# A change to a kernel

A Trainium2 kernel in Tile. Each change is traced through the code before it is run; then its result is given, and at the end why.

## The inputs

From the reference program:

~~~python
D_MODEL = 1024
BATCH = 1
SEQ = 1024
DEPTH = 1
D_MIX = D_MODEL
D_SSM = D_MIX // 2
D_CONV = D_MIX - D_SSM
SSM_GROUP = 16
N_SSM_GROUPS = D_SSM // SSM_GROUP
SSM_STATE = 64
CONV_HEADS = 8
CONV_WIDTH = 3
D_FF = ((8 * D_MODEL // 3 + 127) // 128) * 128
FFN_CONV_WIDTH = 3
N_MOD = 6
D_IN_PROJ = D_SSM + 3 * D_CONV
EPS = 1e-6
DT_MIN = 1e-3
DT_MAX = 1e-1
LAMBDA_RE_MAX = -1e-4
kernel_name = 'hymba_s5_shortconv_convffn_adaln'
_first_inputs = setup_inputs
~~~

The reference program's inputs, by name, type and shape:

~~~text
x: float32 [1, 1024, 1024]
c: float32 [1, 1024]
w_ada: float32 [1, 1024, 6144]
b_ada: float32 [1, 6144]
g_pre_mix: float32 [1, 1024]
g_post_mix: float32 [1, 1024]
w_in: float32 [1, 1024, 2048]
ssm_lam_re: float32 [1, 32, 64]
ssm_lam_im: float32 [1, 32, 64]
ssm_log_step: float32 [1, 32]
ssm_b_re: float32 [1, 32, 64, 16]
ssm_b_im: float32 [1, 32, 64, 16]
ssm_c_re: float32 [1, 32, 16, 64]
ssm_c_im: float32 [1, 32, 16, 64]
ssm_d: float32 [1, 512]
glu_w: float32 [1, 512, 512]
glu_b: float32 [1, 512]
g_out_ssm: float32 [1, 512]
conv_w: float32 [1, 3, 512]
g_out_conv: float32 [1, 512]
w_out: float32 [1, 1024, 1024]
g_pre_ffn: float32 [1, 1024]
g_post_ffn: float32 [1, 1024]
w_up: float32 [1, 1024, 5632]
ffn_conv_w: float32 [1, 3, 5632]
w_down: float32 [1, 2816, 1024]
~~~

## The kernel

This version passes the check below. Parts that the changes do not touch are left out, as marked.

~~~python
import math
from contextlib import ExitStack
import numpy as np
import concourse.bass as bass
import concourse.tile as tile
from concourse import mybir
from concourse._compat import with_exitstack
F32 = mybir.dt.float32
F32R = mybir.dt.float32r
I32 = mybir.dt.int32
AF = mybir.ActivationFunctionType
ALU = mybir.AluOpType
ADD, SUB, MUL = ALU.add, ALU.subtract, ALU.mult
P = 128
D = 1024
T = 1024
KD = D // P
DFF = 2816
NFF = DFF // P
H = 512
NT = 4
GRP = 2
EPS = 1e-6
_VC = {}
_n = 0
for _name, _w in (
    ("c", 8), ("b_ada", 48), ("g_pre_mix", 8), ("g_post_mix", 8), ("g_pre_ffn", 8), ("g_post_ffn", 8),
    ("glu_b", 4), ("g_out_ssm", 4), ("g_out_conv", 4), ("conv_w", 12), ("ffn_conv_w", 132),
):
    _VC[_name] = (_n, _n + _w)
    _n += _w
NVEC = _n
_SC = {}
# ... lines 34 to 39 left out
NSSM = _n
_CC = {}
# ... lines 42 to 45 left out
NCON = _n
NKEEP = _CC["exp_a"][0]
def _constants():
    c = np.zeros((P, NCON), np.float32)
    ch = np.arange(P)
    c[:, slice(*_CC["ident"])] = np.eye(P, dtype=np.float32)
    c[:, slice(*_CC["ones"])] = 1.0
    for name, ename, width in (("ind_a", "exp_a", 16), ("ind_b", "exp_b", 64)):
        per = P // width
        ind = np.zeros((P, NT, 32), np.float32)
        for t in range(NT):
            ind[ch, t, t * per + ch // width] = 1.0
        c[:, slice(*_CC[name])] = ind.reshape(P, NT * 32)
        exp = np.zeros((4, 32, NT, P), np.float32)
        exp[:] = ind.transpose(2, 1, 0)[None]
        c[:, slice(*_CC[ename])] = exp.reshape(P, NT * P)
    return c
@with_exitstack
def hybrid_layer(ctx, tc, xT, w_ada0, w_ada1, w_u, w_bcv, w_out, w_up, w_down, glu_w, vec, ssm, con, outT):
    nc = tc.nc
    pe, dve, act, pool = nc.tensor, nc.vector, nc.scalar, nc.gpsimd
    cp = ctx.enter_context(tc.tile_pool(name="const", bufs=1, side="left"))
    wp = ctx.enter_context(tc.tile_pool(name="wraw", bufs=3, side="left"))
    hp = ctx.enter_context(tc.tile_pool(name="whl", bufs=2, side="left"))
    kp2 = ctx.enter_context(tc.tile_pool(name="k2", bufs=50, side="left"))
    pbig = ctx.enter_context(tc.tile_pool(name="pbig", bufs=3, space=bass.MemoryType.PSUM))
    psm = ctx.enter_context(tc.tile_pool(name="psm", bufs=2, space=bass.MemoryType.PSUM))
    mix = ExitStack()
    fp = mix.enter_context(tc.tile_pool(name="k4", bufs=10, side="right"))
    uid = [0]
    def nm(s):
        uid[0] += 1
        return f"{s}_{uid[0]}"
    def big(shape=(P, 1024)):
        return pbig.tile(list(shape), F32, tag="big", name=nm("big"))
    def small(w=512):
        return psm.tile([P, w], F32, tag="sm", name=nm("sm"))
    def f4(s="f"):
        return fp.tile([P, T], F32, tag="f4", name=nm(s))
    def r2(s="r"):
        return kp2.tile([P, H], F32R, tag="k2", name=nm(s))
    def k2(s="t"):
        return kp2.tile([P, H], F32, tag="k2", name=nm(s))
    def raw(s="w"):
        return wp.tile([P, 1024], F32, tag="raw", name=nm(s))
    def load(dst, src):
        nc.sync.dma_start(dst, src)
    def split_w(rw):
        t = hp.tile([P, 2, 1024], F32R, tag="hl", name=nm("hl"))
        act.copy(t[:, 0, :], rw)
        pool.tensor_tensor(t[:, 1, :], rw, t[:, 0, :].bitcast(F32), SUB)
        return t
    def rsqrt(dst, src, inv_n, tmp, eps=EPS):
        v, a = tmp
        dve.tensor_scalar(v, src, inv_n, eps, MUL, ADD)
        dve.tensor_scalar(a.bitcast(I32), v.bitcast(I32), 1, None, ALU.logical_shift_right)
        dve.tensor_scalar(dst.bitcast(I32), a.bitcast(I32), -1, 0x5F375A86, MUL, ADD)
        for _ in range(3):
            dve.tensor_tensor(a, dst, dst, MUL)
            dve.scalar_tensor_tensor(a, a, -0.5, v, MUL, MUL)
            dve.scalar_tensor_tensor(dst, a, 1.5, dst, ADD, MUL)
    ct = cp.tile([P, NKEEP], F32, name="con")
    vt = cp.tile([P, NVEC], F32, name="vec")
    sst = ExitStack()
    sp = sst.enter_context(tc.tile_pool(name="ssm", bufs=1, side="right"))
    st = sp.tile([P, NSSM], F32, name="ssm")
    load(vt, vec)
    load(st, ssm)
    load(ct, con[:, :NKEEP])
    def V(name, i=0):
        lo = _VC[name][0] + i
        return vt[:, lo : lo + 1]
    def C(name, lo=0, hi=None):
        a, b = _CC[name]
        return ct[:, a + lo : (b if hi is None else a + hi)]
    ident = C("ident")
    one = C("ones", 0, 1)
    xk = []
    for k in range(KD):
        t = f4("x")
        load(t, xT[k * P : (k + 1) * P, :])
        xk.append(t)
    ss = None
    for k in range(KD):
        q = f4("sq")
        act.activation(q, xk[k], AF.Square)
        if ss is None:
            ss = q
        else:
            dve.tensor_tensor(ss, ss, q, ADD)
    def token_rstd(sq_sum, blocks):
        s8 = small()
        for b in range(blocks):
            pe.matmul(s8[:, b : b + 1], sq_sum[:, b * P : (b + 1) * P], one, start=True, stop=True)
        n3 = cp.tile([P, 3, 8], F32, tag="nrm", name=nm("nrm"), bufs=3)
        r = n3[:, 0, :blocks]
        rsqrt(r, s8[:, :blocks], 1.0 / D, (n3[:, 1, :blocks], n3[:, 2, :blocks]))
        rb = big() if blocks == 8 else small()
        for b in range(blocks):
            pe.transpose(rb[:, b * P : (b + 1) * P], n3[:, 0, b : b + 1].to_broadcast([P, P]), ident)
        return rb
    cc = cp.tile([P, 8], F32, name="cact")
    act.activation(cc, vt[:, slice(*_VC["c"])], AF.Sigmoid)
    dve.tensor_tensor(cc, cc, vt[:, slice(*_VC["c"])], MUL)
    mod = cp.tile([P, 6, 8], F32, name="mod")
    def ada_steps(m):
        pa = cp.tile([P, 1024], F32, tag="pa", name=nm("pa"), bufs=1)
        for k in range(KD):
            w = raw("wa")
            load(w, w_ada1[m - 2, k])
            if k == 0:
                dve.tensor_scalar(pa, w, cc[:, 0:1], None, MUL)
            else:
                dve.scalar_tensor_tensor(pa, w, cc[:, k : k + 1], pa, MUL, ADD)
            yield
        s8 = small()
        for d in range(8):
            pe.matmul(s8[:, d : d + 1], pa[:, d * P : (d + 1) * P], one, start=True, stop=True)
        dve.tensor_tensor(mod[:, m, :], s8[:, :8], vt[:, _VC["b_ada"][0] + m * 8 : _VC["b_ada"][0] + (m + 1) * 8], ADD)
        yield
    col = cp.tile([P, 4, 8], F32, name="col")
    def scale_col(i, m, g):
        dve.scalar_tensor_tensor(col[:, i, :], mod[:, m, :], 1.0, vt[:, slice(*_VC[g])], ADD, MUL)
    def gate_col(i, m, g):
        dve.tensor_tensor(col[:, i, :], mod[:, m, :], vt[:, slice(*_VC[g])], MUL)
    rb_ps = token_rstd(ss, 8)
    rb = f4("rb")
    act.copy(rb, rb_ps)
    for k in range(KD):
        (dve if k == 0 else pool).tensor_tensor(xk[k], xk[k], rb, MUL)
    hT = [[[None, None], [None, None]] for _ in range(KD)]
    mc = small()
    def make_h(k):
        for m in (1, 0):
            w = raw("wa")
            load(w, w_ada0[k, m])
            pa = cp.tile([P, P], F32, tag="pa0", name=nm("pa"), bufs=2)
            for r in range(KD):
                wr = w[:, r * P : (r + 1) * P]
                if r == 0:
                    dve.tensor_scalar(pa, wr, cc[:, 0:1], None, MUL)
                else:
                    dve.scalar_tensor_tensor(pa, wr, cc[:, r : r + 1], pa, MUL, ADD)
            pe.matmul(mc[:, 2 * k + m : 2 * k + m + 1], pa, one, start=True, stop=True)
        ba = vt[:, _VC["b_ada"][0] : _VC["b_ada"][0] + 16].rearrange("p (m k) -> p m k", m=2)[:, :, k]
        dve.tensor_tensor(mod[:, 0:2, k], mc[:, 2 * k : 2 * k + 2], ba, ADD)
        dve.scalar_tensor_tensor(col[:, 0, k : k + 1], mod[:, 1, k : k + 1], 1.0, V("g_pre_mix", k), ADD, MUL)
        sc, sh = col[:, 0, k : k + 1], mod[:, 0, k : k + 1]
        for hf in range(2):
            sl = slice(hf * H, (hf + 1) * H)
            hh, hl = r2("hh"), r2("hl")
            act.activation(hh, xk[k][:, sl], AF.Identity, bias=sh, scale=sc)
            hT[k][0][hf], hT[k][1][hf] = hh, hl
        dve.tensor_scalar(xk[k], xk[k], sc, sh, MUL, ADD)
        for hf in range(2):
            sl = slice(hf * H, (hf + 1) * H)
            (dve, pool)[hf].tensor_tensor(hT[k][1][hf], xk[k][:, sl], hT[k][0][hf].bitcast(F32), SUB)
    def mm3(outs, wh, wl, xh, xl, start, stop):
        n = len(outs)
        for i in range(n):
            pe.matmul(outs[i], wh, xh[i], start=start, stop=False)
        for i in range(n):
            pe.matmul(outs[i], wh, xl[i], start=False, stop=False)
        for i in range(n):
            pe.matmul(outs[i], wl, xh[i], start=False, stop=stop)
    u_dr = tc.dram_tile([NT, 1024, P], F32, name="u_dr")
    z_dr = tc.dram_tile([NT, 1024, P], F32, name="z_dr")
    k_dr = tc.dram_tile([NT, P, 240], F32, name="k_dr")
    up = [big() for _ in range(3)]
    uh = small()
    uo = [[t[:, :H], t[:, H:]] for t in up] + [[uh]]
    for kk in range(KD // 2):
        w = raw("wu")
        load(w, w_u[kk])
        hl = split_w(w)
        for k2_ in range(2):
            k = kk * 2 + k2_
            make_h(k)
            for c4 in range(NT):
                o = k2_ * H + c4 * P
                n = len(uo[c4])
                mm3(uo[c4], hl[:, 0, o : o + P], hl[:, 1, o : o + P], hT[k][0][:n], hT[k][1][:n], k == 0, k == KD - 1)
    def store_u(c4, t):
        nc.scalar.dma_start(u_dr[c4].rearrange("(ch j) c -> ch (j c)", j=8), t)
    for c4 in range(3):
        t = f4("u")
        act.copy(t, up[c4])
        store_u(c4, t)
    u3 = f4("u")
    act.copy(u3[:, :H], uh)
    w = raw("wu")
    load(w, w_bcv[0])
    hl = split_w(w)
    uh = small()
    for k in range(KD):
        ks = slice(k * P, (k + 1) * P)
        mm3([uh], hl[:, 0, ks], hl[:, 1, ks], hT[k][0][1:], hT[k][1][1:], k == 0, k == KD - 1)
    act.copy(u3[:, H:], uh)
    store_u(3, u3)
    q16 = [P, 16]
    pt_n = [0]
    def pt(w=16):
        pt_n[0] += 1
        return sp.tile([P, w], F32, name=f"pt{pt_n[0]}")
    def S(name):
        return st[:, slice(*_SC[name])]
    def ts(o, a, s1, op1, s2=None, op2=None):
        if s2 is None:
            dve.tensor_scalar(o, a, s1, None, op1)
        else:
            dve.tensor_scalar(o, a, s1, s2, op1, op2)
    def tt(o, a, b, op, eng=None):
        (eng or dve).tensor_tensor(o, a, b, op)
    def stt(o, a, s, b, op0, op1):
        dve.scalar_tensor_tensor(o, a, s, b, op0, op1)
    LN2_HI, LN2_LO = 0.693359375, -2.12194440e-4
    MAGIC = 12582912.0
    tA, tB, tC, tD = pt(), pt(), pt(), pt()
    tI = sp.tile([P, 16], I32, name="ptI")
# ... lines 265 to 298 left out
    sn, cs = pt(), pt()
    ts(sn, tD, 1.0 / math.factorial(13), MUL)
    for n, sg in ((11, -1), (9, 1), (7, -1), (5, 1), (3, -1)):
# ... lines 302 to 304 left out
    for n, sg in ((12, 1), (10, -1), (8, 1), (6, -1), (4, 1), (2, -1)):
# ... lines 306 to 328 left out
    La = sp.tile([P, 2, 16, 9], F32, name="La")
    Ld = sp.tile([P, 2, 16, 8], F32, name="Ld")
# ... lines 331 to 334 left out
    cx = sp.tile([P, 2, 16, 4], F32, name="cx")
# ... lines 336 to 354 left out
    for _ in range(3):
        tt(tA, Rr, Rr, MUL)
        tt(tB, Ri, Ri, MUL)
        stt(Ri, Rr, 2.0, Ri, MUL, MUL)
        tt(Rr, tA, tB, SUB)
    Bb = sp.tile([P, 2, 16, 16], F32, name="Bb")
    Cn = sp.tile([P, 2, 16, 16], F32, name="Cn")
    def tmp():
        return k2("tmp")
    bt = tmp().rearrange("p (i q h) -> p i q h", i=2, q=16)
    Br = S("b_re").rearrange("p (q h) -> p q h", q=16)
    Bi = S("b_im").rearrange("p (q h) -> p q h", q=16)
    Cr = S("c_re").rearrange("p (q h) -> p q h", q=16)
    Ci = S("c_im").rearrange("p (q h) -> p q h", q=16)
    krb = kr.unsqueeze(2).to_broadcast([P, 16, 16])
    kib = ki.unsqueeze(2).to_broadcast([P, 16, 16])
    tt(bt[:, 0], Br, krb, MUL)
    tt(bt[:, 1], Bi, kib, MUL)
    tt(Bb[:, 0], bt[:, 0], bt[:, 1], SUB)
    tt(bt[:, 0], Br, kib, MUL)
    tt(bt[:, 1], Bi, krb, MUL)
    tt(Bb[:, 1], bt[:, 0], bt[:, 1], ADD)
    ts(Cn[:, 0], Cr, -1.0, MUL)
    ts(Cn[:, 1], Ci, -1.0, MUL)
    zs = [[[None, None], [None, None]] for _ in range(NT)]
    def cmul_table(eng, out_r, out_i, ar, ai, br, bi, bin_, brn, shape, n):
        x, y = tmp(), tmp()
        xv = x[:, :n].rearrange("p (q h m) -> p q h m", q=shape[0], h=shape[1])
        yv = y[:, :n].rearrange("p (q h m) -> p q h m", q=shape[0], h=shape[1])
        tt(xv, ar, br, MUL, eng)
        tt(yv, ai, bi, MUL, eng)
        tt(out_r, x[:, :n], y[:, :n], SUB, eng)
        x, y = tmp(), tmp()
        xv = x[:, :n].rearrange("p (q h m) -> p q h m", q=shape[0], h=shape[1])
        yv = y[:, :n].rearrange("p (q h m) -> p q h m", q=shape[0], h=shape[1])
        tt(xv, ar, bin_, MUL, eng)
        tt(yv, ai, brn, MUL, eng)
        tt(out_i, x[:, :n], y[:, :n], ADD, eng)
    def ssm_tables(s):
        q0 = 4 * s
        qs = slice(q0, q0 + 4)
        CL = sp.tile([P, 2, 4, 16, 8], F32, tag="CL", name=nm("CL"), bufs=1)
        sh = [P, 4, 16, 8]
        def m_(x):
            return x[:, qs, :].unsqueeze(2).to_broadcast(sh)
        def h_(x):
            return x[:, qs, :].unsqueeze(3).to_broadcast(sh)
        eng = pool if s == 0 else dve
        cmul_table(
            eng, CL[:, 0].rearrange("p q h m -> p (q h m)"), CL[:, 1].rearrange("p q h m -> p (q h m)"),
            m_(La[:, 0, :, 1:]), m_(La[:, 1, :, 1:]), h_(Cr), h_(Ci), h_(Cn[:, 1]), h_(Cn[:, 0]), (4, 16), 512,
        )
        Bd = k2("Bd")[:, :256].rearrange("p (i q h) -> p i q h", i=2, q=4)
        pool.memset(Bd, 0.0)
        pool.tensor_copy(Bd[0:64, :, :, 0:16], Bb[0:64, :, qs, :])
        pool.tensor_copy(Bd[64:128, :, :, 16:32], Bb[64:128, :, qs, :])
        kp = small(128)
        for q in range(4):
            o = kp[32 * q : 32 * q + 32, :]
            for i, c0 in enumerate((Cr, Cn[:, 1])):
                pe.matmul(o[:, 0:16], Bd[:, i, q, :], c0[:, q0 + q, :], start=i == 0, stop=i == 1)
            for i in range(2):
                pe.matmul(o[:, 16:], Bd[:, i, q, :], CL[:, i, q, :, 0:7].rearrange("p h m -> p m h"), start=i == 0, stop=i == 1)
        K = k2("K")[:, :240]
        pool.memset(K[:, :112], 0.0)
        tt(K[:, 112:128], kp[:, 0:16], S("d")[:, 16 * s : 16 * s + 16], ADD)
        act.copy(K[:, 128:240], kp[:, 16:128])
        nc.scalar.dma_start(k_dr[s], K)
        Tr = sp.tile([P, 8, P], F32, tag="Tr", name=nm("Tr"), bufs=1)
# ... lines 424 to 427 left out
        Tz = sp.tile([P, 8, 16, 8], F32, tag="Tz", name=nm("Tz"), bufs=1)
        act.copy(Tz, Tr.rearrange("p g (j h) -> p g h j", h=16))
        WB = sp.tile([P, 2, 512], F32, tag="WB", name=nm("WB"), bufs=1)
        sh2 = [P, 4, 16, 8]
        def m2(x):
            return x[:, qs, :].unsqueeze(2).to_broadcast(sh2)
        def h2(x):
            return x[:, qs, :].unsqueeze(3).to_broadcast(sh2)
# ... lines 436 to 443 left out
        WBT = sp.tile([P, 1024], F32, tag="WBT", name=nm("WBT"), bufs=1)
        act.copy(WBT, wps)
        Pt = sp.tile([P, 2, 4, P], F32, tag="Pt", name=nm("Pt"), bufs=1)
# ... lines 447 to 459 left out
    def ssm_set(s, tabs):
        q0 = 4 * s
        CL, Tz, WBT, Pt = tabs
        UT = f4("UT")
# ... lines 464 to 487 left out
        St = sp.tile([P, 2, 4, P], F32, tag="St", name=nm("St"), bufs=1)
        pool.memset(St[:, :, :, 0:1], 0.0)
        a3 = a.rearrange("p (q c) -> p q c", c=P)[:, :, : P - 1]
        c3 = c.rearrange("p (q c) -> p q c", c=P)[:, :, : P - 1]
        b, d = tmp()[:, :508].rearrange("p (q c) -> p q c", q=4), tmp()[:, :508].rearrange("p (q c) -> p q c", q=4)
        tt(b, a3, Pt[:, 0, :, : P - 1], MUL)
        tt(d, c3, Pt[:, 1, :, : P - 1], MUL)
        tt(St[:, 0, :, 1:], b, d, SUB)
        b, d = tmp()[:, :508].rearrange("p (q c) -> p q c", q=4), tmp()[:, :508].rearrange("p (q c) -> p q c", q=4)
        tt(b, a3, Pt[:, 1, :, : P - 1], MUL)
        tt(d, c3, Pt[:, 0, :, : P - 1], MUL)
        tt(St[:, 1, :, 1:], b, d, ADD)
        Yp = big()
        for q in range(4):
            for e in range(2):
                g = 2 * q + e
                o = Yp[:, e * H + q * P : e * H + (q + 1) * P]
                pe.matmul(o, Tz[:, g].rearrange("p h j -> p (h j)"), UT[:, g * P : (g + 1) * P], start=True, stop=False)
                r = slice(e * 64, e * 64 + 64)
                pe.matmul(o, CL[r, 0, q].rearrange("p h m -> p (h m)"), St[r, 0, q, :], start=False, stop=False)
                pe.matmul(o, CL[r, 1, q].rearrange("p h m -> p (h m)"), St[r, 1, q, :], start=False, stop=True)
        z2 = f4("z2")
        act.activation(z2, Yp, AF.Square)
        stt(z2, z2, 1.0 / 0.044715, Yp, ADD, MUL)
# ... lines 512 to 519 left out
        for hf in range(2):
            sl = slice(hf * H, (hf + 1) * H)
            a, b = r2("zh"), r2("zl")
            act.copy(a, z[:, sl])
            pool.tensor_tensor(b, z[:, sl], a.bitcast(F32), SUB)
            zs[s][0][hf], zs[s][1][hf] = a, b
    def taps(acc, src, w1, w0):
        stt(acc[:, P:], src[:, : T - P], w1, acc[:, P:], MUL, ADD)
        stt(acc[:, 1:P], src[:, T - P : T - 1], w1, acc[:, 1:P], MUL, ADD)
        stt(acc[:, 2 * P :], src[:, : T - 2 * P], w0, acc[:, 2 * P :], MUL, ADD)
        a2 = acc[:, : 2 * P].rearrange("p (j c) -> p j c", c=P)[:, :, 1:]
        s2 = src[:, T - 2 * P :].rearrange("p (j c) -> p j c", c=P)[:, :, : P - 1]
        stt(a2, s2, w0, a2, MUL, ADD)
    def proj(wsrc):
        w = raw("wb")
        load(w, wsrc)
        hl = split_w(w)
        o = big()
        oo = [o[:, :H], o[:, H:]]
        for k in range(KD):
            ks = slice(k * P, (k + 1) * P)
            mm3(oo, hl[:, 0, ks], hl[:, 1, ks], hT[k][0], hT[k][1], k == 0, k == KD - 1)
        return o
    expr = {}
    ex = f4("ex")
    load(ex, con[:, NKEEP:])
    for i, nme in enumerate(("exp_a", "exp_b")):
        t = sp.tile([P, NT, P], F32R, name="r" + nme)
        act.copy(t, ex[:, i * H : (i + 1) * H].rearrange("p (t c) -> p t c", c=P))
        expr[nme] = t
    def head_stats(sq, stat, ind, c4):
        for hf in range(2):
            pe.matmul(
                stat[32 * hf : 32 * hf + 32, :], C(ind, 32 * c4, 32 * c4 + 32), sq[:, hf * H : (hf + 1) * H],
                start=c4 == 0, stop=c4 == NT - 1,
            )
    def head_rstd(stat, width, eps):
        n3 = [k2("hn")[:64] for _ in range(3)]
        rsqrt(n3[0], stat[:64], 1.0 / width, n3[1:], eps)
        hl = [r2("hr")[:64] for _ in range(2)]
        act.copy(hl[0], n3[0])
        tt(hl[1], n3[0], hl[0].bitcast(F32), SUB)
        return hl
    yT = [[[None, None], [None, None]] for _ in range(KD)]
    def head_apply(y, c4, gcol, hl, ex, slot):
        R = big()
        for hf in range(2):
            rr = slice(32 * hf, 32 * hf + 32)
            for i in range(2):
                pe.matmul(R[:, hf * H : (hf + 1) * H], ex[rr, c4, :], hl[i][rr, :], start=i == 0, stop=i == 1)
        stt(y, y, gcol, R, MUL, MUL)
        for hf in range(2):
            sl = slice(hf * H, (hf + 1) * H)
            a, b = r2("yh"), r2("yl")
            act.copy(a, y[:, sl])
            tt(b, y[:, sl], a.bitcast(F32), SUB)
            yT[slot][0][hf], yT[slot][1][hf] = a, b
    def ada_rest():
        for m in (2, 4, 3, 5):
            yield from ada_steps(m)
    ada = ada_rest()
    yB = [None] * NT
    statB = None
    for c4 in range(NT):
        tabs = ssm_tables(c4)
        ssm_set(c4, tabs)
        cgp = proj(w_bcv[5 + c4])
        p = f4("p")
        act.copy(p, cgp)
        vp = proj(w_bcv[9 + c4])
        tt(p, p, vp, MUL)
        yb = f4("yb")
        act.activation(yb, p, AF.Copy, scale=V("conv_w", 3 * c4 + 2))
        taps(yb, p, V("conv_w", 3 * c4 + 1), V("conv_w", 3 * c4))
        bp = proj(w_bcv[1 + c4])
        tt(yb, yb, bp, MUL)
        yB[c4] = yb
        for _ in range(9):
            next(ada, None)
    gate_col(1, 2, "g_post_mix")
    scale_col(2, 4, "g_pre_ffn")
    gate_col(3, 5, "g_post_ffn")
    statB = small()
    for c4 in range(NT):
        q = f4("sqb")
        act.activation(q, yB[c4], AF.Square)
        head_stats(q, statB, "ind_b", c4)
    hB = head_rstd(statB, 64, EPS)
    zt = [None] * NT
    statA = small()
    gl = None
    for c4 in range(NT):
        if c4 % 2 == 0:
            w = raw("wg")
            load(w, glu_w[c4 // 2])
            gl = split_w(w)
        o = big()
        oo = [o[:, :H], o[:, H:]]
        for k in range(NT):
            ks = slice((c4 % 2) * H + k * P, (c4 % 2) * H + (k + 1) * P)
            mm3(oo, gl[:, 0, ks], gl[:, 1, ks], zs[k][0], zs[k][1], k == 0, k == NT - 1)
        sg = f4("sg")
        act.activation(sg, o, AF.Sigmoid, bias=V("glu_b", c4), scale=0.5)
        ya = f4("ya")
        for hf in range(2):
            pool.tensor_tensor(ya[:, hf * H : (hf + 1) * H], zs[c4][0][hf].bitcast(F32), zs[c4][1][hf].bitcast(F32), ADD)
        tt(ya, ya, sg, MUL)
        zt[c4] = ya
        q = f4("sqa")
        act.activation(q, zt[c4], AF.Square)
        head_stats(q, statA, "ind_a", c4)
    hA = head_rstd(statA, 16, 4.0 * EPS)
    for c4 in range(NT):
        head_apply(yB[c4], c4, V("g_out_conv", c4), hB, expr["exp_b"], 4 + c4)
    for c4 in range(NT):
        head_apply(zt[c4], c4, V("g_out_ssm", c4), hA, expr["exp_a"], c4)
    sst.close()
    wst = ExitStack()
    op = wst.enter_context(tc.tile_pool(name="mixout", bufs=1, side="right", reuse_waits="tile"))
    x2_dr = tc.dram_tile([D, T], F32, name="x2_dr")
    h2 = [[[None, None], [None, None]] for _ in range(KD)]
    corder = [4, 5, 6, 7, 0, 1, 2, 3]
    def f2(s, bufs=16):
        return op.tile([P, H], F32, tag=s, name=nm(s), bufs=bufs)
    def sum_sq(dst, q, first):
        pool.tensor_tensor(dst, *((q[:, 0, :], q[:, 1, :]) if first else (dst, q[:, 0, :])), ADD)
        if not first:
            pool.tensor_tensor(dst, dst, q[:, 1, :], ADD)
    for hf in range(2):
        sl = slice(hf * H, (hf + 1) * H)
        og4 = [f4("og") for _ in range(KD // 2)]
        og = [og4[d // 2][:, (d % 2) * H : (d % 2 + 1) * H] for d in range(KD)]
        so = f2("so", 2)
        for dp in range(KD // 2):
            o = big((P, 2, H))
            for d2 in range(2):
                d = 2 * dp + d2
                w = raw("wo")
                load(w, w_out[d])
                hl = split_w(w)
                for i, k in enumerate(corder):
                    ks = slice(k * P, (k + 1) * P)
                    mm3([o[:, d2, :]], hl[:, 0, ks], hl[:, 1, ks], [yT[k][0][hf]], [yT[k][1][hf]], i == 0, i == KD - 1)
                act.activation(og[d], o[:, d2, :], AF.Copy, scale=col[:, 1, d : d + 1])
            q = op.tile([P, 2, H], F32, tag="oq", name=nm("oq"), bufs=2)
# ... lines 665 to 668 left out
        for dp in range(KD // 2):
            q = op.tile([P, 2, H], F32, tag="oq", name=nm("oq"), bufs=2)
# ... lines 671 to 680 left out
        for k in range(KD):
            stt(og[k], og[k], col[:, 2, k : k + 1], r2b, MUL, MUL)
            a, b = r2("h2h"), r2("h2l")
            act.activation(a, og[k], AF.Identity, bias=mod[:, 3, k : k + 1])
            stt(b, og[k], mod[:, 3, k : k + 1], a.bitcast(F32), ADD, SUB)
            h2[k][0][hf], h2[k][1][hf] = a, b
    wst.close()
    mix.close()
    ffp = ctx.enter_context(tc.tile_pool(name="ffn", bufs=1, side="right", reuse_waits="tile"))
    acc = [ffp.tile([P, T], F32, name=f"acc{d}") for d in range(KD)]
    def fw(s, bufs):
        return ffp.tile([P, T], F32, tag=s, name=nm(s), bufs=bufs)
    def up_mm(i, o=None, hl=None, halves=(0, 1)):
        if hl is None:
            w = raw("wu")
            load(w, w_up[i])
            hl = split_w(w)
            o = big()
        oo = [o[:, hf * H : (hf + 1) * H] for hf in halves]
        for k in range(KD):
            ks = slice(k * P, (k + 1) * P)
            mm3(
                oo, hl[:, 0, ks], hl[:, 1, ks], [h2[k][0][hf] for hf in halves], [h2[k][1][hf] for hf in halves],
                k == 0, k == KD - 1,
            )
        return o, hl
    ahead = {}
    for i in (0, NFF):
        ahead[i] = up_mm(i, halves=(0,))
    def up_tile(i):
        if i in ahead:
            o = up_mm(i, *ahead[i], halves=(1,))[0]
        else:
            o = up_mm(i)[0]
        r = fw("cv", 6)
        act.activation(r, o, AF.Copy, scale=V("ffn_conv_w", 3 * i + 2))
        taps(r, o, V("ffn_conv_w", 3 * i + 1), V("ffn_conv_w", 3 * i))
        return r
    def up_pair(i):
        a = up_tile(i)
        v = up_tile(NFF + i)
        sg = fw("cv", 6)
        act.activation(sg, a, AF.Sigmoid)
        pool.tensor_tensor(v, a, v, MUL)
        tt(v, v, sg, MUL)
        g = [[r2("gh"), r2("gh")], [r2("gl"), r2("gl")]]
        for hf in range(2):
            sl = slice(hf * H, (hf + 1) * H)
            act.copy(g[0][hf], v[:, sl])
            tt(g[1][hf], v[:, sl], g[0][hf].bitcast(F32), SUB)
        w = raw("wd")
        load(w, w_down[i * P : (i + 1) * P, :])
        hl = ffp.tile([P, 2, D], F32R, tag="wd", name=nm("wd"), bufs=GRP + 1)
        act.copy(hl[:, 0, :], w)
        pool.tensor_tensor(hl[:, 1, :], w, hl[:, 0, :].bitcast(F32), SUB)
        return g, hl
# ... lines 737 to 762 left out
    for hf in range(2):
        sl = slice(hf * H, (hf + 1) * H)
        so = ffp.tile([P, H], F32, tag="fso", name=nm("fso"), bufs=1)
        for dp in range(KD // 2):
            o = big((P, 2, H))
            for d2 in range(2):
                d = 2 * dp + d2
                ds_ = slice(d * P, (d + 1) * P)
                for n, (g, hl) in enumerate(pend):
                    mm3([o[:, d2, :]], hl[:, 0, ds_], hl[:, 1, ds_], [g[0][hf]], [g[1][hf]], n == 0, n == len(pend) - 1)
                tt(acc[d][:, sl], acc[d][:, sl], o[:, d2, :], ADD)
            q = fw("cv", 6).rearrange("p (a b) -> p a b", a=2)
            for d2 in range(2):
                act.activation(q[:, d2, :], acc[2 * dp + d2][:, sl], AF.Square)
            sum_sq(so, q, dp == 0)
        r3 = token_rstd(so, 4)
        for d in range(KD):
            xr = fw("cv", 6)
            load(xr[:, :H], x2_dr[d * P : (d + 1) * P, sl])
            stt(acc[d][:, sl], acc[d][:, sl], col[:, 3, d : d + 1], r3, MUL, MUL)
            tt(xr[:, H:], xr[:, :H], acc[d][:, sl], ADD)
            load(outT[d * P : (d + 1) * P, sl], xr[:, H:])
_OUT = (1024, 1024)
def _layout(x, c, w_ada, b_ada, g_pre_mix, g_post_mix, w_in, ssm_lam_re, ssm_lam_im, ssm_log_step, ssm_b_re, ssm_b_im,
            ssm_c_re, ssm_c_im, ssm_d, glu_w, glu_b, g_out_ssm, conv_w, g_out_conv, w_out, g_pre_ffn, g_post_ffn, w_up,
            ffn_conv_w, w_down):
    def cols(a):
        return a.reshape(-1, P).T
    def tiles(w):
        k, n = w.shape
        return w.reshape(k // P, P, n // P, P).transpose(2, 1, 0, 3).reshape(n // P, P, k)
    def pairs(a):
        return a.reshape((16, 2) + a.shape[1:])
    w_in = w_in[0]
    vec = np.concatenate(
        [cols(c[0]), cols(b_ada[0]), cols(g_pre_mix[0]), cols(g_post_mix[0]), cols(g_pre_ffn[0]), cols(g_post_ffn[0]),
         cols(glu_b[0]), cols(g_out_ssm[0]), cols(g_out_conv[0]),
         conv_w[0].reshape(3, NT, P).transpose(2, 1, 0).reshape(P, 12),
         ffn_conv_w[0].reshape(3, 2 * NFF, P).transpose(2, 1, 0).reshape(P, 132)], axis=1)
    per_state = [pairs(a[0]).transpose(1, 2, 0).reshape(P, 16) for a in (ssm_lam_re, ssm_lam_im)]
    steps = np.repeat(ssm_log_step[0].reshape(16, 2).T[:, None, :], 64, axis=1).reshape(P, 16)
    bs = [pairs(a[0]).transpose(1, 2, 0, 3).reshape(P, 256) for a in (ssm_b_re, ssm_b_im)]
    cs = [pairs(a[0]).transpose(1, 3, 0, 2).reshape(P, 256) for a in (ssm_c_re, ssm_c_im)]
    dd = np.zeros((8, 16, NT, 16), np.float32)
    i16 = np.arange(16)
    dd[:, i16, :, i16] = ssm_d[0].reshape(NT, 8, 16).transpose(2, 1, 0)
    ssm = np.concatenate(per_state + [steps] + bs + cs + [dd.reshape(P, 64)], axis=1)
    return {
        "xT": x[0].reshape(P, 8, D).transpose(2, 1, 0).reshape(D, T),
        "w_ada0": w_ada[0][:, : 2 * D].reshape(8, P, 2, 8, P).transpose(3, 2, 1, 0, 4).reshape(8, 2, P, D),
        "w_ada1": w_ada[0][:, 2 * D :].reshape(8, P, 4, D).transpose(2, 0, 1, 3),
        "w_u": w_in[:, :H].reshape(4, 2, P, H).transpose(0, 2, 1, 3).reshape(4, P, 1024),
        "w_bcv": tiles(w_in[:, H - P :]),
        "w_out": tiles(w_out[0]),
        "w_up": tiles(w_up[0]),
        "w_down": w_down[0],
        "glu_w": tiles(glu_w[0]).reshape(2, 2, P, H).transpose(0, 2, 1, 3).reshape(2, P, 1024),
        "vec": vec,
        "ssm": ssm,
        "con": _constants(),
    }
def kernel(**inputs):
# ... lines 825 to 831 left out
    for name, a in laid.items():
        a = np.ascontiguousarray(a)
        arrays[f"in_{name}_dram"] = a
        args.append(nc.dram_tensor(f"in_{name}_dram", a.shape, _mybir.dt.from_np(a.dtype), kind="ExternalInput").ap())
    args.append(nc.dram_tensor("out_0_dram", _OUT, F32, kind="ExternalOutput").ap())
# ... lines 837 to 842 left out
~~~

## The check

Each version is built for the chip and then run in the instruction-level simulator with its race detector on. The run must end, and the outputs must be finite and agree with the reference within bounds. A version can fail by a data race, a semaphore race, a deadlock, NaN or inf, wrong values, a read of memory that it has not written, or a refusal by the build. The simulator fills memory that was never written with NaN and refuses most reads of bytes that still belong to an earlier tile. Tile gives a tile its slot at its first write; tiles of one tag take their slots in the order in which the code first writes them, while other ready work may be reordered; a deadlock over slots is found when the kernel is built.

## Change 1, to the kernel above

~~~diff
--- before.py
+++ after.py
@@ -24,7 +24,7 @@
 _VC = {}
 _n = 0
 for _name, _w in (
-    ("c", 8), ("b_ada", 48), ("g_pre_mix", 8), ("g_post_mix", 8), ("g_pre_ffn", 8), ("g_post_ffn", 8),
+    ("b_ada", 48), ("g_pre_mix", 8), ("g_post_mix", 8), ("g_pre_ffn", 8), ("g_post_ffn", 8),
     ("glu_b", 4), ("g_out_ssm", 4), ("g_out_conv", 4), ("conv_w", 12), ("ffn_conv_w", 132),
 ):
     _VC[_name] = (_n, _n + _w)
@@ -61,12 +61,12 @@
         c[:, slice(*_CC[ename])] = exp.reshape(P, NT * P)
     return c
 @with_exitstack
-def hybrid_layer(ctx, tc, xT, w_ada0, w_ada1, w_u, w_bcv, w_out, w_up, w_down, glu_w, vec, ssm, con, outT):
+def hybrid_layer(ctx, tc, xT, c, w_adaT, w_u, w_bcv, w_out, w_up, w_down, glu_w, vec, ssm, con, outT):
     nc = tc.nc
     pe, dve, act, pool = nc.tensor, nc.vector, nc.scalar, nc.gpsimd
     cp = ctx.enter_context(tc.tile_pool(name="const", bufs=1, side="left"))
     wp = ctx.enter_context(tc.tile_pool(name="wraw", bufs=3, side="left"))
-    hp = ctx.enter_context(tc.tile_pool(name="whl", bufs=2, side="left"))
+    hp = ctx.enter_context(tc.tile_pool(name="whl", bufs=3, side="left"))
     kp2 = ctx.enter_context(tc.tile_pool(name="k2", bufs=50, side="left"))
     pbig = ctx.enter_context(tc.tile_pool(name="pbig", bufs=3, space=bass.MemoryType.PSUM))
     psm = ctx.enter_context(tc.tile_pool(name="psm", bufs=2, space=bass.MemoryType.PSUM))
@@ -90,10 +90,13 @@
         return wp.tile([P, 1024], F32, tag="raw", name=nm(s))
     def load(dst, src):
         nc.sync.dma_start(dst, src)
-    def split_w(rw):
-        t = hp.tile([P, 2, 1024], F32R, tag="hl", name=nm("hl"))
-        act.copy(t[:, 0, :], rw)
-        pool.tensor_tensor(t[:, 1, :], rw, t[:, 0, :].bitcast(F32), SUB)
+    def weights(src):
+        with tc.high_priority():
+            w = raw()
+            load(w, src)
+            t = hp.tile([P, 2, 1024], F32R, tag="hl", name=nm("hl"))
+            act.copy(t[:, 0, :], w)
+            dve.tensor_tensor(t[:, 1, :], w, t[:, 0, :].bitcast(F32), SUB)
         return t
     def rsqrt(dst, src, inv_n, tmp, eps=EPS):
         v, a = tmp
@@ -109,9 +112,10 @@
     sst = ExitStack()
     sp = sst.enter_context(tc.tile_pool(name="ssm", bufs=1, side="right"))
     st = sp.tile([P, NSSM], F32, name="ssm")
-    load(vt, vec)
-    load(st, ssm)
-    load(ct, con[:, :NKEEP])
+    cbc = cp.tile([P, D], F32, name="cbc")
+    nc.scalar.dma_start(vt, vec)
+    nc.scalar.dma_start(ct, con[:, :NKEEP])
+    nc.scalar.dma_start(cbc, c.to_broadcast([P, D]))
     def V(name, i=0):
         lo = _VC[name][0] + i
         return vt[:, lo : lo + 1]
@@ -125,6 +129,7 @@
         t = f4("x")
         load(t, xT[k * P : (k + 1) * P, :])
         xk.append(t)
+    load(st, ssm)
     ss = None
     for k in range(KD):
         q = f4("sq")
@@ -144,25 +149,20 @@
         for b in range(blocks):
             pe.transpose(rb[:, b * P : (b + 1) * P], n3[:, 0, b : b + 1].to_broadcast([P, P]), ident)
         return rb
-    cc = cp.tile([P, 8], F32, name="cact")
-    act.activation(cc, vt[:, slice(*_VC["c"])], AF.Sigmoid)
-    dve.tensor_tensor(cc, cc, vt[:, slice(*_VC["c"])], MUL)
+    cs_ = f4("cs")
+    act.activation(cs_, cbc, AF.Sigmoid)
+    dve.tensor_tensor(cbc, cbc, cs_, MUL)
     mod = cp.tile([P, 6, 8], F32, name="mod")
+    def ada_block(m, k, w):
+        with tc.high_priority():
+            load(w, w_adaT[m * D + k * P : m * D + (k + 1) * P, :])
+        dve.scalar_tensor_tensor(w, w, 1.0, cbc, MUL, MUL, accum_out=mod[:, m, k : k + 1])
+        b = _VC["b_ada"][0] + m * 8 + k
+        dve.tensor_tensor(mod[:, m, k : k + 1], mod[:, m, k : k + 1], vt[:, b : b + 1], ADD)
     def ada_steps(m):
-        pa = cp.tile([P, 1024], F32, tag="pa", name=nm("pa"), bufs=1)
         for k in range(KD):
-            w = raw("wa")
-            load(w, w_ada1[m - 2, k])
-            if k == 0:
-                dve.tensor_scalar(pa, w, cc[:, 0:1], None, MUL)
-            else:
-                dve.scalar_tensor_tensor(pa, w, cc[:, k : k + 1], pa, MUL, ADD)
+            ada_block(m, k, raw("wa"))
             yield
-        s8 = small()
-        for d in range(8):
-            pe.matmul(s8[:, d : d + 1], pa[:, d * P : (d + 1) * P], one, start=True, stop=True)
-        dve.tensor_tensor(mod[:, m, :], s8[:, :8], vt[:, _VC["b_ada"][0] + m * 8 : _VC["b_ada"][0] + (m + 1) * 8], ADD)
-        yield
     col = cp.tile([P, 4, 8], F32, name="col")
     def scale_col(i, m, g):
         dve.scalar_tensor_tensor(col[:, i, :], mod[:, m, :], 1.0, vt[:, slice(*_VC[g])], ADD, MUL)
@@ -174,21 +174,9 @@
     for k in range(KD):
         (dve if k == 0 else pool).tensor_tensor(xk[k], xk[k], rb, MUL)
     hT = [[[None, None], [None, None]] for _ in range(KD)]
-    mc = small()
     def make_h(k):
         for m in (1, 0):
-            w = raw("wa")
-            load(w, w_ada0[k, m])
-            pa = cp.tile([P, P], F32, tag="pa0", name=nm("pa"), bufs=2)
-            for r in range(KD):
-                wr = w[:, r * P : (r + 1) * P]
-                if r == 0:
-                    dve.tensor_scalar(pa, wr, cc[:, 0:1], None, MUL)
-                else:
-                    dve.scalar_tensor_tensor(pa, wr, cc[:, r : r + 1], pa, MUL, ADD)
-            pe.matmul(mc[:, 2 * k + m : 2 * k + m + 1], pa, one, start=True, stop=True)
-        ba = vt[:, _VC["b_ada"][0] : _VC["b_ada"][0] + 16].rearrange("p (m k) -> p m k", m=2)[:, :, k]
-        dve.tensor_tensor(mod[:, 0:2, k], mc[:, 2 * k : 2 * k + 2], ba, ADD)
+            ada_block(m, k, sp.tile([P, 1024], F32, tag=("Tr", "Tz", "WBT", "St")[(2 * k + m) % 4], name=nm("wa"), bufs=1))
         dve.scalar_tensor_tensor(col[:, 0, k : k + 1], mod[:, 1, k : k + 1], 1.0, V("g_pre_mix", k), ADD, MUL)
         sc, sh = col[:, 0, k : k + 1], mod[:, 0, k : k + 1]
         for hf in range(2):
@@ -215,9 +203,7 @@
     uh = small()
     uo = [[t[:, :H], t[:, H:]] for t in up] + [[uh]]
     for kk in range(KD // 2):
-        w = raw("wu")
-        load(w, w_u[kk])
-        hl = split_w(w)
+        hl = weights(w_u[kk])
         for k2_ in range(2):
             k = kk * 2 + k2_
             make_h(k)
@@ -233,9 +219,7 @@
         store_u(c4, t)
     u3 = f4("u")
     act.copy(u3[:, :H], uh)
-    w = raw("wu")
-    load(w, w_bcv[0])
-    hl = split_w(w)
+    hl = weights(w_bcv[0])
     uh = small()
     for k in range(KD):
         ks = slice(k * P, (k + 1) * P)
@@ -531,9 +515,7 @@
         s2 = src[:, T - 2 * P :].rearrange("p (j c) -> p j c", c=P)[:, :, : P - 1]
         stt(a2, s2, w0, a2, MUL, ADD)
     def proj(wsrc):
-        w = raw("wb")
-        load(w, wsrc)
-        hl = split_w(w)
+        hl = weights(wsrc)
         o = big()
         oo = [o[:, :H], o[:, H:]]
         for k in range(KD):
@@ -594,7 +576,7 @@
         bp = proj(w_bcv[1 + c4])
         tt(yb, yb, bp, MUL)
         yB[c4] = yb
-        for _ in range(9):
+        for _ in range(8):
             next(ada, None)
     gate_col(1, 2, "g_post_mix")
     scale_col(2, 4, "g_pre_ffn")
@@ -610,9 +592,7 @@
     gl = None
     for c4 in range(NT):
         if c4 % 2 == 0:
-            w = raw("wg")
-            load(w, glu_w[c4 // 2])
-            gl = split_w(w)
+            gl = weights(glu_w[c4 // 2])
         o = big()
         oo = [o[:, :H], o[:, H:]]
         for k in range(NT):
@@ -654,9 +634,7 @@
             o = big((P, 2, H))
             for d2 in range(2):
                 d = 2 * dp + d2
-                w = raw("wo")
-                load(w, w_out[d])
-                hl = split_w(w)
+                hl = weights(w_out[d])
                 for i, k in enumerate(corder):
                     ks = slice(k * P, (k + 1) * P)
                     mm3([o[:, d2, :]], hl[:, 0, ks], hl[:, 1, ks], [yT[k][0][hf]], [yT[k][1][hf]], i == 0, i == KD - 1)
@@ -692,9 +670,7 @@
         return ffp.tile([P, T], F32, tag=s, name=nm(s), bufs=bufs)
     def up_mm(i, o=None, hl=None, halves=(0, 1)):
         if hl is None:
-            w = raw("wu")
-            load(w, w_up[i])
-            hl = split_w(w)
+            hl = weights(w_up[i])
             o = big()
         oo = [o[:, hf * H : (hf + 1) * H] for hf in halves]
         for k in range(KD):
@@ -795,7 +771,7 @@
         return a.reshape((16, 2) + a.shape[1:])
     w_in = w_in[0]
     vec = np.concatenate(
-        [cols(c[0]), cols(b_ada[0]), cols(g_pre_mix[0]), cols(g_post_mix[0]), cols(g_pre_ffn[0]), cols(g_post_ffn[0]),
+        [cols(b_ada[0]), cols(g_pre_mix[0]), cols(g_post_mix[0]), cols(g_pre_ffn[0]), cols(g_post_ffn[0]),
          cols(glu_b[0]), cols(g_out_ssm[0]), cols(g_out_conv[0]),
          conv_w[0].reshape(3, NT, P).transpose(2, 1, 0).reshape(P, 12),
          ffn_conv_w[0].reshape(3, 2 * NFF, P).transpose(2, 1, 0).reshape(P, 132)], axis=1)
@@ -809,8 +785,8 @@
     ssm = np.concatenate(per_state + [steps] + bs + cs + [dd.reshape(P, 64)], axis=1)
     return {
         "xT": x[0].reshape(P, 8, D).transpose(2, 1, 0).reshape(D, T),
-        "w_ada0": w_ada[0][:, : 2 * D].reshape(8, P, 2, 8, P).transpose(3, 2, 1, 0, 4).reshape(8, 2, P, D),
-        "w_ada1": w_ada[0][:, 2 * D :].reshape(8, P, 4, D).transpose(2, 0, 1, 3),
+        "c": c,
+        "w_adaT": w_ada[0].T,
         "w_u": w_in[:, :H].reshape(4, 2, P, H).transpose(0, 2, 1, 3).reshape(4, P, 1024),
         "w_bcv": tiles(w_in[:, H - P :]),
         "w_out": tiles(w_out[0]),
~~~

### Trace

1. The hunks, in order.
 - `_VC`: `("c", 8)` is removed, so every later offset and `NVEC` fall by 8.
 - Signature: `c` and `w_adaT` replace `w_ada0` and `w_ada1`; `whl` goes from `bufs=2` to `bufs=3`.
 - `split_w` becomes `weights`, which has a `tc.high_priority()` load, an ACT copy, and the subtraction on DVE instead of Pool.
 - Loads: `vt`, `ct` and the new `cbc` [P,1024] go on the ACT queue; `load(st, ssm)` moves after the x loads.
 - `cact` is removed; `cs_` (tag `f4`) is added, and `cbc` becomes c·sigmoid(c).
 - `ada_block` does a row dot product with `accum_out` into `mod`; the `pa` tag and the PSUM `s8` go.
 - `make_h`: `pa0` and `mc` go; the weights land in `sp` tags Tr, Tz, WBT and St.
 - The callers use `weights`; `range(9)` becomes `range(8)`.
 - Host: `vec` loses c, and `"c"` and `"w_adaT"` are added.

2. `_VC` against the host: `_VC` starts with `b_ada`, and `vec` now starts with `cols(b_ada[0])`. Widths: 48+8·4+4·3+12+132 = 236 = NVEC. Before, it was 244. No printed line still reads `_VC["c"]`. The names match.

3. Argument order: the signature has xT, c, w_adaT, w_u, and the dict returns the same order, which `for name, a in laid.items()` appends. `c` is indexed `c[0]` with D columns, so it is [1,1024] and `c.to_broadcast([P, D])` repeats it over partitions. A DMA source may repeat. Part of `kernel` is left out; the order closes on the printed loop.

4. Is the modulation math the same? Row m·1024+k·128+p of `w_ada[0].T` is output column m·1024+k·128+p. `dve.scalar_tensor_tensor(w, w, 1.0, cbc, MUL, MUL, accum_out=mod[:, m, k : k + 1])` sums w·silu(c) over 1024 inputs. `vt` column b_ada+8m+k holds the bias of that same row p under `cols`. For m=0,k=0 the rows are 0..127; for m=2,k=3, 2432..2559; for m=5,k=7, 6016..6143, the last of 6144. The values agree. The operands are fp32 in SBUF and all start at partition 0, and `w` overlaps its own input exactly.

5. The generator: m in (2,4,3,5) with 8 yields each is 32 yields. The consumer does 4·8 = 32 `next` calls, and each block's work precedes its yield. So `mod` for 2 to 5 is traced complete before `gate_col(1, 2, ...)`. The old count was 9 per m because of the extra yield after `s8`. `mod[:,0:2]` is written in `make_h` before `col[:, 0, k]` reads it.

6. Could the accumulate into `mod` be read stale by the next DVE add? The Trainium skill's VectorE page warns that DRAIN does not make a same-engine read safe. Here the read is through a tracked tile operand, `mod[:, m, k : k + 1]`, and Tile emits the waits. Whether `accum_out` is tracked rests on its being an output operand of the instruction, as `mod` is named there.

7. Slots of the `sp` tags in `make_h`: (2k+m)%4 gives for k=0 index 1 (Tz), 0 (Tr); k=1 index 3 (St), 2 (WBT); k=7 (15,14) again St, WBT. Each tile's last reader is its own dot product on DVE, so the next load waits only on that. Later `Tr`, `Tz`, `WBT` and `St` in `ssm_tables` and `ssm_set` are the same 4096 bytes. No reader of a `make_h` tile comes after another tile of that tag, so no cycle is seen.

8. The `raw` ring: `weights` and `ada_steps` share 3 slots, and each tile is freed by the ACT copy and DVE subtraction or by the dot product. With `hl` the holder of a slot is released by matmuls traced before the next `weights`; in the glu loop `gl` serves two `c4`, with one live at a time. `ahead` holds two `hl` of now three slots. `up_mm(i, halves=(0,))` for i=0 and 22 takes two; the next allocations come after. Closes.

9. PSUM: `mc` is gone and `small()` has fewer users; `uh` then has one of two `sm` slots, the `token_rstd` tile having been read. `cs_` in `f4` has its last read in `cbc`'s multiply. Live there are 8 x tiles plus up to two others in 10 slots: `ss` holds one and `q` another until added. `cs_` follows the last `q`, `rb` comes later. When `cs_` needs a slot, 8 x + `ss` + the last `q` are 10; the last `q` is released after its add. Closes.

10. SBUF space: does one more `hl` slot fit? Growth is `whl` +8192, `cbc` +4096, `pa` −4096, `pa0` −1024, `cact` −32, `vt` −32: net +7104 bytes per partition. This is not small, so the printed tiles are added up.

11. New left side, bytes per partition:
 - `ct` is `_CC` up to `exp_a`: at least ident 128 + ones 1 + ind_a 128 + ind_b 128 = 385 columns = 1540 (lines 42 to 45 are left out; `C("ones", 0, 1)` needs at least one column).
 - `vt` 944, `cbc` 4096, `nrm` 3·96 = 288, `mod` 192, `col` 128: const totals 7188.
 - `wraw` 3·4096 = 12288; `whl` 3·8192 = 24576; `k2` 50·2048 = 102400.
 - Left sum: 146452.

12. New right side while `sst` is open:
 - `k4` 10·4096 = 40960.
 - `st`: 3·16+4·256+64 = 1136 columns = 4544.
 - CL, Tr, Tz, WB, WBT, Pt, St: 7·4096 = 28672.
 - `rexp_a` and `rexp_b` 4096; `La` 1152, `Ld` 1024, `cx` 512; `Bb` and `Cn` 4096.
 - printed `pt` tiles tA to tD, ptI, sn, cs: 7·64 = 448.
 - ssm sum: 44544. Right sum: 85504.

13. Total: 146452 + 85504 = 231956 bytes, before hidden `pt` tiles and padding. The Trainium skill's SBUF page gives 224 KiB active per partition, 229376 bytes, about 208 KiB of it after the DMA scratch. The total is 2580 bytes above even the physical size. The earlier version sums to 231956 − 7104 = 224852: inside 229376 but above 208 KiB, so its build evidently has nearly the whole 224 KiB, and its spare room was at most 4524 bytes.

14. Could these pools not coexist? `cp`, `wp`, `hp` and `kp2` are entered in `ctx` for the whole kernel, `fp` in `mix`, and `sp` in `sst`, which closes only at `sst.close()` after `head_apply`. All seven `ssm` tags and all slots of `k2`, `f4`, `raw` and `hl` are used before that. Every ring has more tiles than slots: `hT` alone takes 32 of `k2`, and `hl` has 4 for `w_u` and 13 in the projections. Nothing printed lets left and right overlap.

15. Ranking: the dataflow changes of steps 2 to 9 show no fault. The allocation overrun is independent of schedule and is met before anything runs. Remaining doubt lies in the allocator possibly reusing bytes between tags. The expected end is that the build reports no SBUF space for the pools, with the third `hl` slot of 8 KiB as the cause.

Verdict before the run: the build refuses it (chance of passing: 8 in 100).

### Result

The version was refused by the build.

~~~text
ValueError: Not enough space for pool "ssm" with 44.6875 kb per partition, max_allocated=0 in MemoryType.SB. There was 39.78125 kb per partition left
  Pool allocated at kernel.py:113
  line 814, in kernel: hybrid_layer(tc, *args)
~~~

## Trying a fix

Steps 10 to 13 found this fault. The message gives pool "ssm" 44.6875 kb against 39.78125 left, 4.90625 short. A repair must free 5024 bytes; the third `whl` slot holds 8192, and `k2` needs its 50 slots for `hT`, `zs` and temporaries.

~~~diff
--- before.py
+++ after.py
@@ -67,5 +67,5 @@
     cp = ctx.enter_context(tc.tile_pool(name="const", bufs=1, side="left"))
     wp = ctx.enter_context(tc.tile_pool(name="wraw", bufs=3, side="left"))
-    hp = ctx.enter_context(tc.tile_pool(name="whl", bufs=3, side="left"))
+    hp = ctx.enter_context(tc.tile_pool(name="whl", bufs=2, side="left"))
     kp2 = ctx.enter_context(tc.tile_pool(name="k2", bufs=50, side="left"))
     pbig = ctx.enter_context(tc.tile_pool(name="pbig", bufs=3, space=bass.MemoryType.PSUM))
~~~

The left side loses 8192 bytes, so "ssm" finds 47.78125 kb for its 44.6875, and the left side ends 1088 bytes below the passing version, which covers the later pools too. Two `hl` slots carried the same matmul order before: `ahead` fills both, and both are last read before `up_mm(1)`. The remaining risk is a second fault behind the refusal, in `accum_out`, the broadcast load or the high-priority blocks, none of which has yet run; it looks small. Chance of passing: 85 in 100.

The patched version passed the check.

The run confirms that one fewer `whl` slot makes the pools fit and that nothing behind the refusal fails the check; it was not run on a chip. The patch cures the fault and gives up the change's third `hl` slot. "`k2` needs its 50 slots" is not established: the printed `hT` and `zs` tiles hold 48, and no run tried fewer.

## Why change 1 failed

The deciding rule is the message's: pools open together must fit in SBUF, and the build places them before anything runs. `ssm` did not grow, since the `make_h` tiles reuse its tags at the same size; the pools opened earlier grew by 7104 bytes. The passing kernel was protected only by about 2080 spare bytes.

On a chip. The build refuses this version, so no program exists and nothing reaches a chip.

The trace in hindsight. The trace's verdict was right. Steps 10 to 13 decided it: the growth of 7104 recounts exactly. Step 8 leaves out `raw("wd")` in `up_pair`, whose subtraction is still on Pool. The 44544 for `ssm` was a lower bound, as stated; the message gives 45760, so left-out `pt` tiles and padding likely account for 1216. The overrun of 2580 bytes was likewise a lower bound; the shortfall is 5024. Step 13's spare room of "at most 4524" holds at 2080.

The message settles step 15's doubt: `ssm` is reserved whole. The trace's other pools plus the reported remainder make at least 228148 bytes, so this kernel's build has more than the Trainium skill's 208 KiB.

The trace stopped at `ssm`. With three `hl` slots a second overrun was likely in `ffn`: with `mix` closed 40736 + 40960 = 81696 bytes remain, while its printed tiles need 83968. The patched version has 89888 there. Step 6 rested on a guess that `accum_out` is tracked; the patched version keeps `ada_block` unchanged and passed, which supports it.

To carry over. When a change adds slots or constant tiles to long-lived pools, sum in bytes every pool open at once, and repeat the sum for each pool opened later in the same space.
